# A change to a kernel

A Trainium2 kernel in Tile for eight cores. Each change is traced through the code before it is run; then its result is given, and at the end why.

## The inputs

From the reference program:

~~~python
D_MODEL = 2048
BATCH = 1
SEQ = 512
DEPTH = 1
N_META = 16
EXPAND = 2
D_MIX = EXPAND * D_MODEL
D_CONV_BR = D_MIX // 2
D_SSD = D_MIX - D_CONV_BR
SSD_HEAD_DIM = 64
SSD_HEADS = D_SSD // SSD_HEAD_DIM
SSD_GROUPS = 8
SSD_HEADS_PER_GROUP = SSD_HEADS // SSD_GROUPS
SSD_STATE = 128
SSD_CONV_WIDTH = 4
SSD_CHUNK = 128
D_XBC = D_SSD + 2 * SSD_GROUPS * SSD_STATE
CONF_WIDTH = 31
D_IN_PROJ = 3 * D_CONV_BR + D_SSD + D_XBC + SSD_HEADS
EPS = 1e-5
kernel_name = "hymba_conformer_ssd_hybrid"
_first_inputs = setup_float32
_narrow_inputs = setup_float32
~~~

The reference program's inputs, by name, type and shape, before any split over the cores:

~~~text
x: bfloat16 [1, 512, 2048]
meta_tokens: bfloat16 [16, 2048]
norm_w: bfloat16 [1, 2048]
w_in: bfloat16 [1, 2048, 12320]
conf_dw_w: bfloat16 [1, 31, 2048]
conf_dw_b: bfloat16 [1, 2048]
conf_ln_g: bfloat16 [1, 2048]
conf_ln_b: bfloat16 [1, 2048]
ssd_conv_w: bfloat16 [1, 4, 4096]
ssd_conv_b: bfloat16 [1, 4096]
dt_bias: bfloat16 [1, 32]
A_log: bfloat16 [1, 32]
D_skip: bfloat16 [1, 32]
ssd_norm_w: bfloat16 [1, 2048]
w_out: bfloat16 [1, 4096, 2048]
final_norm_w: bfloat16 [2048]
~~~

## The kernel

This version passes the check below. Parts that the changes do not touch are left out, as marked.

~~~python
from contextlib import ExitStack
import concourse.bass as bass
from concourse import mybir
from concourse.kernels.custom_comms.mesh import tile_mesh_allgather_device, tile_mesh_einops_device
from concourse.libnrt import PhysicalAddress, get_dma_mask_from_physical, logical_to_physical_core_id
ACT = mybir.ActivationFunctionType
OP = mybir.AluOpType
AX = mybir.AxisListType
BF = mybir.dt.bfloat16
F32 = mybir.dt.float32
I32 = mybir.dt.int32
EPS = 1e-5
# ... lines 13 to 27 left out
def kernel(tc, ins, outs):
    nc = tc.nc
    pe, dve, act, pool, sp = nc.tensor, nc.vector, nc.scalar, nc.gpsimd, nc.sync
# ... lines 31 to 33 left out
    with ExitStack() as st:
        cp = st.enter_context(tc.sbuf_pool(name="const", bufs=1))
        ps_mm = st.enter_context(tc.psum_pool(name="psmm", bufs=4))
        ps_tp = st.enter_context(tc.psum_pool(name="pstp", bufs=2))
        ps_sm = st.enter_context(tc.psum_pool(name="pssm", bufs=1))
        ps_s3 = st.enter_context(tc.psum_pool(name="pss3", bufs=1))
        wk = st.enter_context(tc.sbuf_pool(name="work", bufs=2))
        st.enter_context(tc.manual_schedule(engines={mybir.EngineType.PE}))
        def bank(pool_, tag, shape=(128, 512), dtype=F32):
            return pool_.tile(list(shape), dtype, tag=tag, name=tag)
        def mm_bank(shape=(128, 512), dtype=F32):
            return bank(ps_mm, "mm", shape, dtype)
        def tp_bank(shape=(128, 512), dtype=F32):
            return bank(ps_tp, "tp", shape, dtype)
        def sm_bank(shape=(128, 512), dtype=F32):
            return bank(ps_sm, "sm", shape, dtype)
        def s3_bank(shape=(128, 512), dtype=F32):
            return bank(ps_s3, "s3", shape, dtype)
        def T(name, shape, dtype=BF, tag=None):
            return cp.tile(list(shape), dtype, name=name, tag=tag or name)
        ident = T("ident", [128, 128])
        identf = T("identf", [128, 128], F32)
        tri = T("tri", [128, 128])
        su = T("su", [128, 128])
        ones = T("ones", [128, 128])
        mhalf = T("mhalf", [128, 8], F32)
        dve.memset(ones[:], 1.0)
# ... lines 61 to 66 stand in the diff
        w_gv = T("w_gv", [128, 2, 16, 256], tag="slot_a")
        w_gate, w_val = w_gv[:, 0], w_gv[:, 1]
        w_xb = T("w_xb", [128, 2, 16, 256], tag="slot_c")
        w_xs, w_bc = w_xb[:, 0], w_xb[:, 1]
        w_cs = T("w_cs", [128, 16, 256])
        w_z = T("w_z", [128, 16, 256])
        w_dt = T("w_dt", [128, 16, 4])
        w_o = T("w_o", [128, 32, 256])
        xall = T("xall", [128, 4, 2048], tag="slot_b")
        xt = [xall[:, i] for i in range(4)]
        xm = T("xm", [16, 2048])
        def load_w(t, base, parts, of=1, lo=0, n=256, mul=256, eng=sp):
            step = 16 // of
            for a in parts:
                eng.dma_start(
                    out=t[:, a * step:(a + 1) * step, lo:lo + n],
                    in_=wv[:, a * step:(a + 1) * step, bass.ds(pid * mul + base, n)],
                )
        R_DWB, R_LNG, R_LNB, R_SNW, R_DSK, R_SCX, R_SBX, R_SCB, R_SBB = 31, 32, 33, 34, 35, 36, 40, 41, 45
# ... lines 86 to 93 left out
        sp.dma_start(out=xt[0][:, 0:1024], in_=x[0, 0:128, 0:1024])
        sp.dma_start(out=xt[0][:, 1024:2048], in_=x[0, 0:128, 1024:2048])
        sp.dma_start(out=nw_r[:], in_=ins["norm_w"][0].rearrange("(k p) -> k p", p=128))
        sp.dma_start(out=xm[:], in_=meta[:, :])
        sp.dma_start(out=xt[1], in_=x[0, 128:256, :])
        load_w(w_xs, 8192, (0,), 2)
        load_w(w_z, 6144, (0,), 2)
        load_w(w_xs, 8192, (1,), 2)
        load_w(w_z, 6144, (1,), 2)
# ... lines 103 to 109 stand in the diff
            sp.dma_start(out=prow[R_SCB:R_SCB + 4, 128 * j:128 * j + 128], in_=scw_d[:, bass.ds(pid * 128 + base, 128)])
            sp.dma_start(out=prow[R_SBB:R_SBB + 1, 128 * j:128 * j + 128], in_=scb_d[:, bass.ds(pid * 128 + base, 128)])
        sp.dma_start(out=prow[0:31, :], in_=ins["conf_dw_w"][0])
        for row, src in ((R_DWB, "conf_dw_b"), (R_LNG, "conf_ln_g"), (R_LNB, "conf_ln_b"), (R_SNW, "ssd_norm_w")):
            sp.dma_start(out=prow[row:row + 1, :], in_=ins[src][:, :])
        sp.dma_start(out=prow[R_DSK:R_DSK + 1, :].rearrange("o (h d) -> o h d", d=64),
# ... lines 116 to 124 stand in the diff
        sp.dma_start(out=xres[:], in_=x[0, :, bass.ds(pid * 256, 256)].rearrange("(t p) c -> p t c", p=128))
        sp.dma_start(out=fw[:], in_=ins["final_norm_w"][:].partition_broadcast(128))
        hT = T("hT", [128, 16, 528])
        nwT = T("nwT", [128, 16], F32)
        def warm_up(n):
            warm = tp_bank()
# ... lines 131 to 147 stand in the diff
            dve.tensor_scalar(out=rs[:rows], in0=ss[:rows, 0:1], scalar1=1.0 / 2048, scalar2=EPS,
                              op0=OP.mult, op1=OP.add)
            rsqrt_cols(rs[:rows], rs[:rows], rows, 1)
            return rs
        def spread(rs, rows, nm):
            diag = wk.tile([128, 128], BF, name="diag" + nm)
# ... lines 154 to 161 stand in the diff
                k = b * per + j
                pe.matmul(pt[:, j, :], lhsT=xtile[:rows, k * 128:(k + 1) * 128],
                          rhs=diag[:rows, :rows], start=True, stop=True)
            if on_act:
                for j in range(per):
                    k = b * per + j
                    act.activation(out=hT[:, k, lo:lo + rows], in_=pt[:, j, :], func=ACT.Copy, scale=nwT[:, k:k + 1])
            else:
                dve.tensor_tensor(out=hT[:, b * per:(b + 1) * per, lo:lo + rows], in0=pt[:],
                                  in1=nwT[:, b * per:(b + 1) * per].unsqueeze(2).to_broadcast([128, per, rows]),
                                  op=OP.mult)
        def proj_steps(ps, w, c0, lo, n, plo, ks=range(16)):
            def one(k):
                pe.matmul(ps[:, plo:plo + n], lhsT=w[:, k, c0:c0 + 128], rhs=hT[:, k, lo:lo + n],
                          start=(k == 0), stop=(k == 15))
            return [lambda k=k: one(k) for k in ks]
        def run(steps, n=None):
            n = len(steps) if n is None else min(n, len(steps))
            for _ in range(n):
                steps.pop(0)()
        def proj(*a, **kw):
            run(proj_steps(*a, **kw))
        dtp = T("dtp", [128, 5, 4], F32)
        dve.memset(dtp[:], 0.0)
        draw = T("draw", [128, 5, 4], F32)
        dve.memset(draw[:], 0.0)
# ... lines 188 to 197 stand in the diff
        d0 = spread(r0, 128, "")
# ... lines 199 to 208 stand in the diff
                (w, c0), b = xg[j], xbk[j]
                if j < 2:
                    proj(b, w, c0, 0, 144, 0, ks)
                else:
                    proj(b, w, c0, 16, 128, 0, ks)
        def part(j, i):
            w, c0 = xg[j]
# ... lines 216 to 226 stand in the diff
        def dt_proj(i):
            rows, lo = (16, 0) if i == 0 else (128, 16 + 128 * (i - 1))
# ... lines 229 to 253 stand in the diff
        prm = T("prm", [128, 2, 46], F32)
        dve.tensor_copy(prm[:], pprm[:])
        dwb, lng, lnb, snw, dsk = (prm[:, :, r] for r in (R_DWB, R_LNG, R_LNB, R_SNW, R_DSK))
        xb = T("xb", [128, 4, 532])
        dve.memset(xb[:, :, 0:4], 0.0)
        xc = [T(f"xc{j}", [128, 528]) for j in range(4)]
        x3 = s3_bank((128, 4, 128))
        act_order = st.enter_context(ExitStack())
        act_order.enter_context(tc.manual_schedule(engines={mybir.EngineType.Activation}))
        a_bc = T("a_bc", [128, 4], F32)
        act.activation(out=a_bc[:], in_=alog[:], func=ACT.Exp)
        for j in range(4):
            w, c0 = xg[j]
            proj(x3[:, j, :], w, c0, 400, 128, 0)
            if j < 2:
# ... lines 269 to 274 stand in the diff
        sp_a = T("sp_a", [128, 5, 4], F32)
        dve.tensor_scalar(out=sp_a[:], in0=draw[:], scalar1=-1.0, scalar2=None, op0=OP.mult)
        dve.tensor_tensor(out=sp_a[:], in0=sp_a[:], in1=draw[:], op=OP.min)
        act.activation(out=sp_a[:], in_=sp_a[:], func=ACT.Exp)
        act.activation(out=sp_a[:], in_=sp_a[:], func=ACT.Ln, bias=1.0)
# ... lines 280 to 290 stand in the diff
        rr = []
        for c in range(4):
            r = wk.tile([128, 4, 128], BF, name="rhs", bufs=4)
# ... lines 294 to 303 stand in the diff
                pe.matmul(pw[32 * s:32 * s + 32, 8 * g:8 * g + 8], lhsT=prow[0:31, 32 * g:32 * g + 32],
                          rhs=ident[0:31, s:32:4], start=True, stop=True)
        w4c = T("w4c", [128, 64])
        act.activation(out=w4c[:], in_=pw[:], func=ACT.Copy, scale=0.5)
        w4 = T("w4", [128, 64, 32])
        pool.tensor_tensor(out=w4[:], in0=w4c[:].unsqueeze(2).to_broadcast([128, 64, 32]),
                           in1=id4[:].unsqueeze(1).to_broadcast([128, 64, 32]), op=OP.mult)
        pg = [(w_gate, 0), (w_val, 0), (w_gate, 128), (w_val, 128)]
        ub = T("ub", [128, 2, 544])
        dve.memset(ub[:, :, 0:14], 0.0)
        dve.memset(ub[:, :, 542:544], 0.0)
        u4 = T("u4", [128, 8, 540])
        gb = []
        def gv_steps(c, p3):
            steps = []
            for i in range(2):
                w, c0 = pg[2 * c + i]
                b = mm_bank((128, 400))
                gb.append(b)
                steps += proj_steps(b, w, c0, 0, 400, 0) + proj_steps(p3[:, i, :], w, c0, 400, 128, 0)
            return steps
        def gated(c, p3):
            bg, bv = gb[2 * c], gb[2 * c + 1]
            th = wk.tile([128, 528], F32, name="th")
            act.activation(out=th[:, 0:400], in_=bg[:], func=ACT.Tanh, scale=0.5)
            act.activation(out=th[:, 400:528], in_=p3[:, 0, :], func=ACT.Tanh, scale=0.5)
            dve.scalar_tensor_tensor(out=ub[:, c, 14:414], in0=th[:, 0:400], scalar=1.0, in1=bv[:],
                                     op0=OP.add, op1=OP.mult)
            dve.scalar_tensor_tensor(out=ub[:, c, 414:542], in0=th[:, 400:528], scalar=1.0, in1=p3[:, 1, :],
                                     op0=OP.add, op1=OP.mult)
            for j in range(4):
                for sft in range(4):
                    d = u4[32 * sft:32 * sft + 32, 4 * c + j, :]
                    src = ub[32 * j:32 * j + 32, c, sft:sft + 540]
# ... lines 338 to 383 stand in the diff
        M = [None] * 5
        def ssd_turn(i):
            rows, lo = (16, 0) if i == 0 else (128, 16 + 128 * (i - 1))
            pt = tp_bank((128, 3, 128), BF)
            for j in (2, 0, 1):
                pe.transpose(pt[:rows, j, :], xc[j][:, lo:lo + rows], ident[:])
            pv = pt[:rows, 0:2, :].rearrange("p c (h d) -> p (c h) d", d=64)
            dve.tensor_tensor(out=xdd[:rows, i], in0=pv,
                              in1=dtd[:rows, i, :].unsqueeze(2).to_broadcast([rows, 4, 64]), op=OP.mult)
            dve.tensor_tensor(out=xdt[:rows, i], in0=pv,
                              in1=dtp[:rows, i, :].unsqueeze(2).to_broadcast([rows, 4, 64]), op=OP.mult)
            act.copy(out=bT[:rows, i, :], in_=pt[:rows, 2, :])
        def ssd_cb(i):
            lo = 16 + 128 * (i - 1)
            pcb = sm_bank((128, 128))
            pe.matmul(pcb[:], lhsT=xc[2][:, lo:lo + 128], rhs=xc[3][:, lo:lo + 128], start=True, stop=True)
            cbm = wk.tile([128, 128], BF, name="cbm")
            dve.tensor_tensor(out=cbm[:], in0=pcb[:], in1=tri[:], op=OP.mult)
            M[i] = wk.tile([128, 4, 128], BF, name="M", bufs=4)
            dve.tensor_tensor(out=M[i][:], in0=L[i - 1][:], in1=cbm[:].unsqueeze(1).to_broadcast([128, 4, 128]),
                              op=OP.mult)
            dve.tensor_tensor(out=E[i - 1][:], in0=E[i - 1][:],
                              in1=xc[3][:, lo:lo + 128].unsqueeze(1).to_broadcast([128, 4, 128]), op=OP.mult)
        state = [None, None]
        def ssd_state(i):
            rows = 16 if i == 0 else 128
            pS = sm_bank((128, 4, 64))
            pe.matmul(pS[:].rearrange("p h d -> p (h d)"), lhsT=bT[:rows, i, :],
                      rhs=xdd[:rows, i].rearrange("p h d -> p (h d)"), start=True, stop=True)
            new = wk.tile([128, 4, 64], F32, name="state")
            if i == 0:
                dve.tensor_copy(new[:], pS[:])
            else:
                dve.tensor_tensor(out=new[:], in0=state[0][:],
                                  in1=dec[:, 1, 4 * i:4 * i + 4].unsqueeze(2).to_broadcast([128, 4, 64]),
                                  op=OP.mult)
                dve.tensor_tensor(out=new[:], in0=new[:], in1=pS[:], op=OP.add)
            nb = wk.tile([128, 4, 64], BF, name="stateb")
            dve.tensor_copy(nb[:], new[:])
            state[0], state[1] = new, nb
        def ssd_y(i):
            for h in range(4):
                o = py[h // 2][64 * (h % 2):64 * (h % 2) + 64, 128 * (i - 1):128 * i]
                pe.matmul(o, lhsT=xdt[:, i, h, :], rhs=M[i][:, h, :], start=True, stop=False)
                pe.matmul(o, lhsT=state[1][:, h, :], rhs=E[i - 1][:, h, :], start=False, stop=True)
# ... lines 429 to 479 stand in the diff
        xch = st.enter_context(ExitStack())
        cc = xch.enter_context(tc.collective(replica_groups=GROUPS, sems=5,
                                             shared_outs=[st_all[:], ys_all[:], yc_all[:]]))
        sems = cc.sems
        def gather(i, dst, src, pat="R p f -> S p R f"):
            return lambda n=cc.remote_dma_broadcast_einops(dst, src, remote_sem=sems[i], repeat=pat): cc.wait_inc(
                sems[i], n, acquire=[dst])
        uc = [T(f"uc{c}", [128, 512]) for c in range(2)]
        uq = [T(f"uq{c}", [128, 512]) for c in range(2)]
        def conv_steps(c, pc):
            def one(b):
                for j in range(4):
                    g = 4 * c + j
                    pe.matmul(pc[32 * j:32 * j + 32, :], lhsT=w4[:, 8 * g + b, :], rhs=u4[:, g, 4 * b:4 * b + 512],
                              start=(b == 0), stop=(b == 7), tile_position=(0, 32 * j))
            return [lambda b=b: one(b) for b in range(8)]
# ... lines 496 to 527 stand in the diff
                for c in range(2):
                    pe.matmul(pst[:, col + t:col + t + 1], lhsT=q[c][:, 128 * t:128 * t + 128], rhs=ones[:, 0:1],
# ... lines 530 to 545 stand in the diff
        dve.tensor_scalar(out=sm[:], in0=pst3[:], scalar1=1.0 / 2048, scalar2=None, op0=OP.mult)
        msq = T("msq", [128, 4], F32)
        dve.tensor_tensor(out=msq[:], in0=sm[:, 0:4], in1=sm[:, 0:4], op=OP.mult)
        var = T("var", [128, 4], F32)
        dve.tensor_tensor(out=var[:], in0=sm[:, 4:8], in1=msq[:], op=OP.subtract)
# ... lines 551 to 564 stand in the diff
        own = T("own", [128, 4], F32)
        hall_b = T("hall", [128, 4, 8, 129], I32, tag="slot_b")
        hall = [hall_b[:, t] for t in range(4)]
        ofin = [T(f"ofin{i}", [128, 2, 2048], tag=tg) for i, tg in enumerate(("w_cs", "w_z"))]
        po = [mm_bank((128, 256)) for _ in range(4)]
        def out_mm(t, src, half, c, first, last, off):
            for r in range(8):
                pe.matmul(po[t][:], lhsT=src[:, r, off:off + 128], rhs=w_o[:, 16 * half + 2 * r + c, :],
                          start=first and r == 0, stop=last and r == 7)
        def finish(t):
            fs = wk.tile([128, 1], F32, name="fs", bufs=4)
            fj = wk.tile([128, 7], F32, name="fj")
            dve.scalar_tensor_tensor(out=fj[:], in0=hall[t][:, 1:8, 128:129].bitcast(F32).rearrange("p r o -> p (r o)"),
                                     scalar=own[:, t:t + 1], in1=zero7[:], op0=OP.add, op1=OP.add, accum_out=fs[:])
            rsqrt_cols(fs[:], fs[:], 128, 1)
            o = ofin[t // 2][:, t % 2]
            blk = lambda a, b: (o[:, 256 * a:256 * b].rearrange("p (r c) -> p r c", c=256),
                                hall[t][:, a:b, 0:128].bitcast(BF))
            act.activation(out=o[:, 0:256], in_=hg[t][:, 0:128].bitcast(BF), func=ACT.Copy, scale=fs[:, 0:1])
            for a, b in ((1, 4), (4, 6)):
                d, sr = blk(a, b)
                dve.tensor_scalar(out=d, in0=sr, scalar1=fs[:, 0:1], scalar2=None, op0=OP.mult)
            d, sr = blk(6, 8)
# ... lines 588 to 625 stand in the diff
                else:
                    h = po[t]
                hj = wk.tile([128, 256], BF, name="hjunk")
                act.activation(out=hj[:], in_=h[:], func=ACT.Square, accum_out=hg[t][:, 128:129].bitcast(F32))
                dve.scalar_tensor_tensor(out=hg[t][:, 0:128].bitcast(BF), in0=h[:], scalar=2048.0 ** 0.5, in1=fw[:],
                                         op0=OP.mult, op1=OP.mult)
                dve.tensor_scalar(out=own[:, t:t + 1], in0=hg[t][:, 128:129].bitcast(F32), scalar1=2048 * EPS,
                                  scalar2=1.0 / 7, op0=OP.add, op1=OP.mult)
                for arm in tc.SwitchCoreId([mybir.EngineType.Pool], n=128):
                    me = arm.logical % 8
                    dst = logical_to_physical_core_id(arm.logical - me, arm.node_id_4)
                    pa = PhysicalAddress.from_phys(dst, node_id=arm.node_id_4)
                    if me:
                        cc.remote_dma(hall[t][:, me, :], hg[t][:], remote_sem=cc.sems[t], pid=pa.pnc,
                                      routing_id=pa.rid, dma_engine_mask=get_dma_mask_from_physical(int(arm) % 128, dst))
                    else:
# ... lines 642 to 644 left out
                        for r in range(1, 8):
                            src = logical_to_physical_core_id(arm.logical + r, arm.node_id_4)
                            inc += bin(get_dma_mask_from_physical(src, dst)).count("1")
# ... lines 648 to 654 left out
~~~

## The check

Each version is built for the chip and then run in the instruction-level simulator with its race detector on. The run must end, and the outputs must be finite and agree with the reference within bounds. A version can fail by a data race, a semaphore race, a deadlock, NaN or inf, wrong values, a read of memory that it has not written, or a refusal by the build. The simulator fills memory that was never written with NaN and refuses most reads of bytes that still belong to an earlier tile. Tile gives a tile its slot at its first write; tiles of one tag take their slots in the order in which the code first writes them, while other ready work may be reordered; a deadlock over slots is found when the kernel is built.

## Change 1, to the kernel above

~~~diff
--- before.py
+++ after.py
@@ -61,6 +61,11 @@
         dve.memset(mhalf[:], -0.5)
         pool.affine_select(out=ident[:], in_=ones[:], pattern=[[-1, 128]], compare_op=OP.is_equal,
                            fill=0.0, base=0, channel_multiplier=1)
+        pool.affine_select(out=tri[:], in_=ones[:], pattern=[[1, 128]], compare_op=OP.is_ge,
+                           fill=0.0, base=0, channel_multiplier=-1)
+        pool.affine_select(out=su[:], in_=ones[:], pattern=[[-1, 128]], compare_op=OP.is_gt,
+                           fill=0.0, base=0, channel_multiplier=1)
+        pool.tensor_copy(identf[:], ident[:])
         def rsqrt_cols(dst, src, rows, n):
             pool.tensor_tensor(out=dst, in0=src, in1=mhalf[:rows, :n], op=OP.pow)
         wv = w_in[0].rearrange("(k p) c -> p k c", p=128)
@@ -103,7 +108,7 @@
         sp.dma_start(out=xt[2], in_=x[0, 256:384, :])
         sp.dma_start(out=xt[3], in_=x[0, 384:512, :])
         load_w(w_dt, 12288, (0,), 1, 0, 4, 4)
-        load_w(w_bc, 10240, (0,), 1, 0, 128, 128)
+        load_w(w_gate, 2048, (0,))
         sp.dma_start(out=prow[R_SCX:R_SCX + 4, :], in_=scw_d[:, bass.ds(pid * 256, 256)])
         sp.dma_start(out=prow[R_SBX:R_SBX + 1, :], in_=scb_d[:, bass.ds(pid * 256, 256)])
         for j, base in enumerate((2048, 3072)):
@@ -116,9 +121,9 @@
                      in_=ins["D_skip"][:, :].unsqueeze(2).to_broadcast([1, 4, 64]))
         sp.dma_start(out=dtb[:], in_=ins["dt_bias"][0].partition_broadcast(128))
         sp.dma_start(out=alog[:], in_=ins["A_log"][0].partition_broadcast(128))
+        load_w(w_val, 0, (0,))
+        load_w(w_bc, 10240, (0,), 1, 0, 128, 128)
         load_w(w_bc, 11264, (0,), 1, 128, 128, 128)
-        load_w(w_gate, 2048, (0,))
-        load_w(w_val, 0, (0,))
         load_w(w_cs, 4096, (0,))
         sp.dma_start(out=w_o[:, 16:32, :], in_=wo_v[:, 16:32, :])
         sp.dma_start(out=w_o[:, 0:16, :], in_=wo_v[:, 0:16, :])
@@ -131,17 +136,17 @@
             for _ in range(n):
                 pe.matmul(warm[:], lhsT=ones[:], rhs=ones[:].unsqueeze(1).to_broadcast([128, 4, 128]),
                           start=True, stop=True)
-        warm_up(14)
-        def mean_sq(xtile, rows, split, nm):
+        def sq_act(xtile, rows, split, nm=""):
             junk = wk.tile([rows, 2048], BF, name="junk" + nm, bufs=1)
             ss = wk.tile([128, 2], F32, name="ss" + nm)
             act.activation(out=junk[:rows, 0:split], in_=xtile[:rows, 0:split], func=ACT.Square,
                            accum_out=ss[:rows, 0:1])
-            if split < 2048:
-                dve.scalar_tensor_tensor(out=junk[:rows, split:], in0=xtile[:rows, split:], scalar=1.0,
-                                         in1=xtile[:rows, split:], op0=OP.mult, op1=OP.mult,
-                                         accum_out=ss[:rows, 1:2])
-                dve.tensor_tensor(out=ss[:rows, 0:1], in0=ss[:rows, 0:1], in1=ss[:rows, 1:2], op=OP.add)
+            return ss, junk, split
+        def sq_dve(xtile, q):
+            ss, junk, split = q
+            dve.scalar_tensor_tensor(out=junk[:, split:], in0=xtile[:, split:], scalar=1.0,
+                                     in1=xtile[:, split:], op0=OP.mult, op1=OP.mult, accum_out=ss[:, 1:2])
+            dve.tensor_tensor(out=ss[:, 0:1], in0=ss[:, 0:1], in1=ss[:, 1:2], op=OP.add)
             return ss
         def root(ss, rows, nm):
             rs = wk.tile([128, 1], F32, name="rs" + nm)
@@ -154,8 +159,6 @@
             dve.tensor_scalar(out=diag[:rows, :rows], in0=ident[:rows, :rows], scalar1=rs[:rows, 0:1],
                               scalar2=None, op0=OP.mult)
             return diag
-        def norm_scale(xtile, rows, split=1152, nm=""):
-            return spread(root(mean_sq(xtile, rows, split, nm), rows, nm), rows, nm)
         def turn(xtile, diag, b, lo, rows=128, per=4, bk=None, on_act=False):
             pt = (bk or tp_bank)((128, per, rows))
             for j in range(per):
@@ -188,10 +191,14 @@
         xg = [(w_xs, 0), (w_xs, 128), (w_z, 0), (w_z, 128)]
         dve_order = st.enter_context(ExitStack())
         dve_order.enter_context(tc.manual_schedule(engines={mybir.EngineType.DVE}))
-        pnw = tp_bank((128, 16), BF)
+        dve_order.enter_context(tc.manual_schedule(engines={mybir.EngineType.Activation}))
+        warm_up(9)
+        pnw = sm_bank((128, 16), BF)
         pe.transpose(pnw[:], nw_r[:], ident[0:16, 0:16])
-        s0 = mean_sq(xt[0], 128, 1024, "")
-        sm0 = mean_sq(xm, 16, 2048, "m")
+        warm_up(6)
+        q0 = sq_act(xt[0], 128, 1024)
+        sm0, _, _ = sq_act(xm, 16, 2048, "m")
+        s0 = sq_dve(xt[0], q0)
         r0 = root(s0, 128, "")
         dve.tensor_copy(nwT[:], pnw[:])
         rm = root(sm0, 16, "m")
@@ -199,10 +206,12 @@
         turn(xt[0], d0, 0, 16)
         turn(xt[0], d0, 1, 16, on_act=True)
         dm = spread(rm, 16, "m")
+        q1 = sq_act(xt[1], 128, 1280)
         turn(xm, dm, 0, 0, 16, 16, bk=sm_bank)
+        r1 = root(sq_dve(xt[1], q1), 128, "")
         turn(xt[0], d0, 2, 16, bk=s3_bank)
         turn(xt[0], d0, 3, 16, on_act=True)
-        dve_order.close()
+        d1 = spread(r1, 128, "")
         xbk = [mm_bank((128, 400)) for _ in xg]
         def tile0(js, ks):
             for j in js:
@@ -216,11 +225,12 @@
             proj(xbk[j], w, c0, 16 + 128 * i, 128, 16 + 128 * i if j < 2 else 128 * i)
         lo8, hi8 = range(8), range(8, 16)
         tile0(range(4), lo8)
-        d1 = norm_scale(xt[1], 128, 1024)
         turn(xt[1], d1, 0, 144)
         turn(xt[1], d1, 1, 144)
         tile0((0, 1), hi8)
+        s2 = sq_dve(xt[2], sq_act(xt[2], 128, 1152))
         turn(xt[1], d1, 2, 144)
+        rn = root(s2, 128, "")
         turn(xt[1], d1, 3, 144)
         tile0((2, 3), hi8)
         pdt = sm_bank((128, 5, 4))
@@ -229,25 +239,31 @@
             for k in range(16):
                 pe.matmul(pdt[:rows, i, :], lhsT=hT[:, k, lo:lo + rows], rhs=w_dt[:, k, :],
                           start=(k == 0), stop=(k == 15))
+        dn = spread(rn, 128, "")
         for i in (1, 2):
             lo = 16 + 128 * i
-            dn = norm_scale(xt[i + 1], 128)
             for j in range(4):
                 part(j, i)
                 if j == 1:
                     turn(xt[i + 1], dn, 0, lo + 128)
                     turn(xt[i + 1], dn, 1, lo + 128)
+                    if i == 1:
+                        s3 = sq_dve(xt[3], sq_act(xt[3], 128, 1152))
                 elif j > 1:
                     turn(xt[i + 1], dn, j, lo + 128)
+                    if i == 1 and j == 2:
+                        rn = root(s3, 128, "")
                 if i == 2 and j < 3:
                     dt_proj(j)
-        pool.affine_select(out=tri[:], in_=ones[:], pattern=[[1, 128]], compare_op=OP.is_ge,
-                           fill=0.0, base=0, channel_multiplier=-1)
-        pool.affine_select(out=su[:], in_=ones[:], pattern=[[-1, 128]], compare_op=OP.is_gt,
-                           fill=0.0, base=0, channel_multiplier=1)
-        pool.tensor_copy(identf[:], ident[:])
+            if i == 1:
+                dn = spread(rn, 128, "")
+        dve_order.close()
         sel = T("sel", [64, 8], F32)
         dve.tensor_reduce(out=sel[:], in_=ident[0:64, 0:64].rearrange("p (r f) -> p f r", f=8), op=OP.add, axis=AX.X)
+        id4 = T("id4", [128, 32])
+        dve.tensor_tensor(out=id4[:], in0=ident[:, 0:32], in1=ident[:, 32:64], op=OP.add)
+        dve.tensor_tensor(out=id4[:], in0=id4[:], in1=ident[:, 64:96], op=OP.add)
+        dve.tensor_tensor(out=id4[:], in0=id4[:], in1=ident[:, 96:128], op=OP.add)
         pprm = tp_bank((128, 2, 46), BF)
         for c in range(2):
             pe.transpose(pprm[:, c, :], prow[:, 128 * c:128 * c + 128], ident[0:46, 0:46])
@@ -269,6 +285,8 @@
                 act.copy(out=xb[:, j, 4:404], in_=xbk[j][:])
                 dt_proj(3 + j)
         act.copy(out=xb[:, 0:2, 404:532], in_=x3[:, 0:2, :])
+        zr = T("zr", [128, 2, 128], F32)
+        act.copy(out=zr[:], in_=x3[:, 2:4, :])
         dtb_bc = dtb[:].unsqueeze(1)
         dve.tensor_tensor(out=draw[:16, 0:1, :], in0=pdt[:16, 0:1, :], in1=dtb_bc[:16], op=OP.add)
         dve.tensor_tensor(out=draw[:, 1:5, :], in0=pdt[:, 1:5, :], in1=dtb_bc.to_broadcast([128, 4, 4]), op=OP.add)
@@ -280,11 +298,6 @@
         dve.scalar_tensor_tensor(out=sp_a[:], in0=draw[:], scalar=0.0, in1=sp_a[:], op0=OP.max, op1=OP.add)
         dve.tensor_copy(dtp[:16, 0:1, :], sp_a[:16, 0:1, :])
         dve.tensor_copy(dtp[:, 1:5, :], sp_a[:, 1:5, :])
-        sz = [T(f"sz{c}", [128, 512]) for c in range(2)]
-        for c in range(2):
-            act.activation(out=sz[c][:, 0:384], in_=xbk[2 + c][:, 0:384], func=ACT.Silu)
-        for c in range(2):
-            act.activation(out=sz[c][:, 384:512], in_=x3[:, 2 + c, :], func=ACT.Silu)
         dAh = T("dAh", [128, 5, 4])
         dve.scalar_tensor_tensor(out=dAh[:], in0=dtp[:], scalar=-1.0,
                                  in1=a_bc[:].unsqueeze(1).to_broadcast([128, 5, 4]), op0=OP.mult, op1=OP.mult)
@@ -294,10 +307,6 @@
             dve.tensor_tensor(out=r[:], in0=tri[:].unsqueeze(1).to_broadcast([128, 4, 128]),
                               in1=dAh[:, c + 1, :].unsqueeze(2).to_broadcast([128, 4, 128]), op=OP.mult)
             rr.append(r)
-        id4 = T("id4", [128, 32])
-        dve.tensor_tensor(out=id4[:], in0=ident[:, 0:32], in1=ident[:, 32:64], op=OP.add)
-        dve.tensor_tensor(out=id4[:], in0=id4[:], in1=ident[:, 64:96], op=OP.add)
-        dve.tensor_tensor(out=id4[:], in0=id4[:], in1=ident[:, 96:128], op=OP.add)
         pw = sm_bank((128, 64))
         for g in range(8):
             for s in range(4):
@@ -338,46 +347,7 @@
                     if sft == j:
                         pool.tensor_copy(d, src)
                     else:
-                        (pool if (j + sft) % 3 == 0 else sp).dma_start(out=d, in_=src)
-        p3c = s3_bank((128, 2, 128))
-        bcb, bcs = [], []
-        for i in range(2):
-            b = mm_bank((128, 400))
-            bcb.append(b)
-            bcs.append(proj_steps(b, w_bc, 128 * i, 0, 400, 0) + proj_steps(p3c[:, i, :], w_bc, 128 * i, 400, 128, 0))
-        def bc_out(i):
-            act.copy(out=xb[:, 2 + i, 4:404], in_=bcb[i][:])
-            act.copy(out=xb[:, 2 + i, 404:532], in_=p3c[:, i, :])
-        run(bcs[0], 16)
-        pdec = sm_bank((128, 2, 20))
-        for j, lhs in enumerate((su, ones)):
-            pe.matmul(pdec[:, j, :], lhsT=lhs[:], rhs=dAh[:].rearrange("p c h -> p (c h)"), start=True, stop=True)
-        dec = T("dec", [128, 2, 20], F32)
-        act.activation(out=dec[:], in_=pdec[:], func=ACT.Exp)
-        dtd = T("dtd", [128, 5, 4], F32)
-        dve.tensor_tensor(out=dtd[:], in0=dtp[:], in1=dec[:, 0, :].rearrange("p (c h) -> p c h", h=4), op=OP.mult)
-        E = [T(f"E{c}", [128, 4, 128]) for c in range(4)]
-        L = [T(f"L{c}", [128, 4, 128]) for c in range(4)]
-        for c in range(4):
-            for lhs, dst in ((ones, E[c]), (su, L[c])):
-                pq = tp_bank()
-                pe.matmul(pq[:], lhsT=lhs[:], rhs=rr[c][:].rearrange("p h q -> p (h q)"), start=True, stop=True)
-                act.activation(out=dst[:].rearrange("p h q -> p (h q)"), in_=pq[:], func=ACT.Exp)
-                run(bcs[0] or bcs[1], 4)
-                if not bcs[0] and len(bcs[1]) == 32:
-                    bc_out(0)
-        run(bcs[1])
-        bc_out(1)
-        for j in range(4):
-            wr, br = (R_SCX, R_SBX) if j < 2 else (R_SCB, R_SBB)
-            a = wk.tile([128, 528], F32, name="cacc", bufs=4)
-            dve.tensor_scalar(out=a[:], in0=xb[:, j, 1:529], scalar1=prm[:, j % 2, wr:wr + 1], scalar2=None,
-                              op0=OP.mult)
-            for t in range(1, 4):
-                dve.scalar_tensor_tensor(out=a[:], in0=xb[:, j, 1 + t:529 + t],
-                                         scalar=prm[:, j % 2, wr + t:wr + t + 1],
-                                         in1=a[:], op0=OP.mult, op1=OP.add)
-            act.activation(out=xc[j][:], in_=a[:], func=ACT.Silu, bias=prm[:, j % 2, br:br + 1])
+                        (sp, pool, act)[(j + sft) % 3].dma_start(out=d, in_=src)
         xdt = T("xdt", [128, 5, 4, 64])
         xdd = T("xdd", [128, 5, 4, 64])
         bT = T("bT", [128, 5, 128])
@@ -429,51 +399,60 @@
         p3a = s3_bank((128, 2, 128))
         g0 = gv_steps(0, p3a)
         run(g0, 20)
-        for i in range(5):
-            ssd_turn(i)
-            run(g0, 4)
-            if i:
-                ssd_cb(i)
+        pdec = sm_bank((128, 2, 20))
+        for j, lhs in enumerate((su, ones)):
+            pe.matmul(pdec[:, j, :], lhsT=lhs[:], rhs=dAh[:].rearrange("p c h -> p (c h)"), start=True, stop=True)
+        dec = T("dec", [128, 2, 20], F32)
+        act.activation(out=dec[:], in_=pdec[:], func=ACT.Exp)
+        dtd = T("dtd", [128, 5, 4], F32)
+        dve.tensor_tensor(out=dtd[:], in0=dtp[:], in1=dec[:, 0, :].rearrange("p (c h) -> p c h", h=4), op=OP.mult)
+        E = [T(f"E{c}", [128, 4, 128]) for c in range(4)]
+        L = [T(f"L{c}", [128, 4, 128]) for c in range(4)]
+        for c in range(4):
+            for lhs, dst in ((ones, E[c]), (su, L[c])):
+                pq = tp_bank()
+                pe.matmul(pq[:], lhsT=lhs[:], rhs=rr[c][:].rearrange("p h q -> p (h q)"), start=True, stop=True)
+                act.activation(out=dst[:].rearrange("p h q -> p (h q)"), in_=pq[:], func=ACT.Exp)
                 run(g0, 4)
         run(g0)
+        sz = [T(f"sz{c}", [128, 512]) for c in range(2)]
+        for c in range(2):
+            act.activation(out=sz[c][:, 0:384], in_=xbk[2 + c][:, 0:384], func=ACT.Silu)
+        for c in range(2):
+            act.activation(out=sz[c][:, 384:512], in_=zr[:, c, :], func=ACT.Silu)
         gated(0, p3a)
-        act_order.close()
-        py = [mm_bank() for _ in range(2)]
         p3b = s3_bank((128, 2, 128))
         g1 = gv_steps(1, p3b)
-        for i in range(4):
-            ssd_state(i)
-            run(g1, 8)
-            ssd_y(i + 1)
-        v = [T(f"v{c}", [128, 512]) for c in range(2)]
-        vq = [T(f"vq{c}", [128, 512]) for c in range(2)]
-        for c in range(2):
-            t = wk.tile([128, 512], BF, name="ydk")
-            dve.scalar_tensor_tensor(out=t[:], in0=xc[c][:, 16:528], scalar=dsk[:, c:c + 1], in1=py[c][:],
-                                     op0=OP.mult, op1=OP.add)
-            dve.tensor_tensor(out=v[c][:], in0=t[:], in1=sz[c][:], op=OP.mult)
-            act.activation(out=vq[c][:], in_=v[c][:], func=ACT.Square)
-        run(g1, 24)
-        pvs = sm_bank((128, 4))
-        for t in range(4):
-            for c in range(2):
-                pe.matmul(pvs[:, t:t + 1], lhsT=vq[c][:, 128 * t:128 * t + 128], rhs=ones[:, 0:1],
-                          start=(c == 0), stop=(c == 1))
-        vr = T("vr", [128, 4], F32)
-        dve.tensor_scalar(out=vr[:], in0=pvs[:], scalar1=1.0 / 256, scalar2=EPS, op0=OP.mult, op1=OP.add)
-        rsqrt_cols(vr[:], vr[:], 128, 4)
-        vrb = T("vrb", [128, 4])
-        dve.tensor_copy(vrb[:], vr[:])
         run(g1)
         gated(1, p3b)
-        scs = []
-        def gate_steps(w, c):
-            b = mm_bank()
-            return b, proj_steps(b, w, 128 * c, 16, 512, 0)
-        def gate_out(nm, c, b, lst):
-            t = T(f"{nm}{c}", [128, 512])
-            act.activation(out=t[:], in_=b[:], func=ACT.Silu)
-            lst.append(t)
+        def conv4(j):
+            wr, br = (R_SCX, R_SBX) if j < 2 else (R_SCB, R_SBB)
+            a = wk.tile([128, 528], F32, name="cacc", bufs=2)
+            dve.tensor_scalar(out=a[:], in0=xb[:, j, 1:529], scalar1=prm[:, j % 2, wr:wr + 1], scalar2=None,
+                              op0=OP.mult)
+            for t in range(1, 4):
+                dve.scalar_tensor_tensor(out=a[:], in0=xb[:, j, 1 + t:529 + t],
+                                         scalar=prm[:, j % 2, wr + t:wr + t + 1],
+                                         in1=a[:], op0=OP.mult, op1=OP.add)
+            act.activation(out=xc[j][:], in_=a[:], func=ACT.Silu, bias=prm[:, j % 2, br:br + 1])
+        conv4(0)
+        conv4(1)
+        p3c = s3_bank((128, 2, 128))
+        bcb, bcs = [], []
+        for i in range(2):
+            b = mm_bank((128, 400))
+            bcb.append(b)
+            bcs.append(proj_steps(b, w_bc, 128 * i, 0, 400, 0) + proj_steps(p3c[:, i, :], w_bc, 128 * i, 400, 128, 0))
+        def bc_out(i):
+            act.copy(out=xb[:, 2 + i, 4:404], in_=bcb[i][:])
+            act.copy(out=xb[:, 2 + i, 404:532], in_=p3c[:, i, :])
+        run(bcs[0])
+        bc_out(0)
+        conv4(2)
+        run(bcs[1])
+        bc_out(1)
+        conv4(3)
+        act_order.close()
         st_all = T("st_all", [64, 128], F32)
         ys_all = T("ys_all", [128, 2, 8, 512], tag="slot_a")
         yc_all = T("yc_all", [128, 2, 8, 512], tag="slot_c")
@@ -496,32 +475,26 @@
         def conv_out(c, pc):
             act.activation(out=uc[c][:], in_=pc[:], func=ACT.Identity, bias=dwb[:, c:c + 1])
             act.activation(out=uq[c][:], in_=uc[c][:], func=ACT.Square)
-        pc0, pc1 = tp_bank(), tp_bank()
-        cv0 = conv_steps(0, pc0)
-        run(cv0, 4)
-        pvr = sm_bank()
-        for t in range(4):
-            pe.matmul(pvr[:, 128 * t:128 * t + 128], lhsT=vrb[:, t:t + 1].to_broadcast([128, 128]),
-                      rhs=ident[:], start=True, stop=True)
-        run(cv0)
+        def gate_steps(w, c):
+            b = mm_bank()
+            return b, proj_steps(b, w, 128 * c, 16, 512, 0)
+        scs = []
+        def gate_out(c, b):
+            t = T(f"scs{c}", [128, 512])
+            act.activation(out=t[:], in_=b[:], func=ACT.Silu)
+            scs.append(t)
+        pc0, pc1 = tp_bank(), s3_bank()
+        run(conv_steps(0, pc0))
         conv_out(0, pc0)
-        ys = T("ys", [128, 2, 2, 256])
-        ys_wait = []
-        for hf in range(2):
-            for c in range(2):
-                dve.scalar_tensor_tensor(out=ys[:, hf, c, :], in0=v[c][:, 256 * hf:256 * hf + 256],
-                                         scalar=snw[:, c:c + 1], in1=pvr[:, 256 * hf:256 * hf + 256],
-                                         op0=OP.mult, op1=OP.mult)
-        def send_ys(hf):
-            ys_wait.append(gather(1 + hf, ys_all[:, hf], ys[:, hf].rearrange("p c t -> p (c t)")))
-        send_ys(0)
-        send_ys(1)
+        run(conv_steps(1, pc1))
+        conv_out(1, pc1)
         cb0, c0s = gate_steps(w_cs, 0)
         cb1, c1s = gate_steps(w_cs, 1)
-        run(c0s, 8)
-        run(conv_steps(1, pc1))
-        conv_out(1, pc1)
-        run(c0s, 5)
+        py = [mm_bank() for _ in range(2)]
+        ssd_turn(0)
+        run(c0s, 2)
+        ssd_turn(1)
+        run(c0s, 2)
         pst = s3_bank((128, 8))
         for q, col in ((uc, 0), (uq, 4)):
             for t in range(4):
@@ -530,16 +503,21 @@
                               start=(c == 0), stop=(c == 1))
         stt = T("stt", [128, 8], F32)
         dve.tensor_copy(stt[:], pst[:])
+        ssd_cb(1)
         run(c0s, 3)
         pst2 = s3_bank((8, 128))
         pe.transpose(pst2[:], stt[:], identf[:])
         st_mine = T("st_mine", [8, 128], F32)
         dve.tensor_copy(st_mine[:], pst2[:])
-        st_wait = gather(0, st_all[:], st_mine[:], "R p f -> S (R p) f")
-        st_wait()
+        gather(0, st_all[:], st_mine[:], "R p f -> S (R p) f")()
+        for i in range(2, 5):
+            ssd_turn(i)
+            run(c0s, 2)
+            ssd_cb(i)
+            run(c0s, 1)
         run(c0s)
-        gate_out("scs", 0, cb0, scs)
-        run(c1s, 10)
+        gate_out(0, cb0)
+        ssd_state(0)
         pst3 = s3_bank((128, 8))
         pe.matmul(pst3[:], lhsT=st_all[:], rhs=sel[:], start=True, stop=True)
         sm = T("smean", [128, 8], F32)
@@ -551,14 +529,47 @@
         dve.tensor_scalar(out=var[:], in0=var[:], scalar1=0.0, scalar2=EPS, op0=OP.max, op1=OP.add)
         lr = T("lr", [128, 4], F32)
         rsqrt_cols(lr[:], var[:], 128, 4)
-        for w in ys_wait:
-            w()
         rsb = T("rsb", [128, 2, 4])
         dve.tensor_copy(rsb[:, 0, :], lr[:])
         dve.scalar_tensor_tensor(out=rsb[:, 1, :], in0=sm[:, 0:4], scalar=-1.0, in1=rsb[:, 0, :],
                                  op0=OP.mult, op1=OP.mult)
+        run(c1s, 5)
+        ssd_y(1)
+        ssd_state(1)
+        run(c1s, 3)
+        RS = []
+        for i in range(2):
+            b = tp_bank()
+            for t in range(4):
+                pe.matmul(b[:, 128 * t:128 * t + 128], lhsT=rsb[:, i, t:t + 1].to_broadcast([128, 128]),
+                          rhs=ident[:], start=True, stop=True)
+            RS.append(b)
+        ssd_y(2)
+        ssd_state(2)
+        run(c1s, 4)
+        ssd_y(3)
+        ssd_state(3)
         run(c1s)
-        gate_out("scs", 1, cb1, scs)
+        gate_out(1, cb1)
+        ssd_y(4)
+        yc_wait = []
+        for c in range(2):
+            t1 = wk.tile([128, 512], F32, name="lnt")
+            dve.tensor_tensor(out=t1[:], in0=uc[c][:], in1=RS[0][:], op=OP.mult)
+            dve.tensor_tensor(out=t1[:], in0=t1[:], in1=RS[1][:], op=OP.add)
+            s1 = wk.tile([128, 512], BF, name="lns")
+            act.activation(out=s1[:], in_=t1[:], func=ACT.Silu, scale=lng[:, c:c + 1], bias=lnb[:, c:c + 1])
+            yc = T(f"yc{c}", [128, 512])
+            dve.tensor_tensor(out=yc[:], in0=s1[:], in1=scs[c][:], op=OP.mult)
+            yc_wait.append(gather(3 + c, yc_all[:, c], yc[:]))
+        v = [T(f"v{c}", [128, 512]) for c in range(2)]
+        vq = [T(f"vq{c}", [128, 512]) for c in range(2)]
+        for c in range(2):
+            t = wk.tile([128, 512], BF, name="ydk")
+            dve.scalar_tensor_tensor(out=t[:], in0=xc[c][:, 16:528], scalar=dsk[:, c:c + 1], in1=py[c][:],
+                                     op0=OP.mult, op1=OP.add)
+            dve.tensor_tensor(out=v[c][:], in0=t[:], in1=sz[c][:], op=OP.mult)
+            act.activation(out=vq[c][:], in_=v[c][:], func=ACT.Square)
         hg = [T(f"hg{t}", [128, 129], I32) for t in range(4)]
         zero7 = T("zero7", [128, 7], F32)
         dve.memset(zero7[:], 0.0)
@@ -588,38 +599,45 @@
             act.activation(out=d, in_=sr, func=ACT.Copy, scale=fs[:, 0:1])
             for lo, hi in (((0, 1024), (1024, 2048)) if t == 3 else ((0, 2048),)):
                 sp.dma_start(out=out[0, 128 * t:128 * t + 128, lo:hi], in_=o[:, lo:hi])
-        def ssd_half(t):
+        def conv_half(c, ts):
+            for t in ts:
+                out_mm(t, yc_all[:, c], 0, c, c == 0, False, 128 * t)
+        yc_wait[0]()
+        conv_half(0, range(2))
+        pvs = sm_bank((128, 4))
+        for t in range(4):
             for c in range(2):
-                out_mm(t, ys_all[:, t // 2], 1, c, c == 0, False, 256 * c + 128 * (t % 2))
-        ssd_half(0)
-        RS = []
-        for i in range(2):
-            b = tp_bank()
-            for t in range(4):
-                pe.matmul(b[:, 128 * t:128 * t + 128], lhsT=rsb[:, i, t:t + 1].to_broadcast([128, 128]),
-                          rhs=ident[:], start=True, stop=True)
-            RS.append(b)
-        yc_wait = []
-        for c in range(2):
-            t1 = wk.tile([128, 512], F32, name="lnt")
-            dve.tensor_tensor(out=t1[:], in0=uc[c][:], in1=RS[0][:], op=OP.mult)
-            dve.tensor_tensor(out=t1[:], in0=t1[:], in1=RS[1][:], op=OP.add)
-            s1 = wk.tile([128, 512], BF, name="lns")
-            act.activation(out=s1[:], in_=t1[:], func=ACT.Silu, scale=lng[:, c:c + 1], bias=lnb[:, c:c + 1])
-            yc = T(f"yc{c}", [128, 512])
-            dve.tensor_tensor(out=yc[:], in0=s1[:], in1=scs[c][:], op=OP.mult)
-            yc_wait.append(gather(3 + c, yc_all[:, c], yc[:]))
-        for w in yc_wait:
+                pe.matmul(pvs[:, t:t + 1], lhsT=vq[c][:, 128 * t:128 * t + 128], rhs=ones[:, 0:1],
+                          start=(c == 0), stop=(c == 1))
+        vr = T("vr", [128, 4], F32)
+        dve.tensor_scalar(out=vr[:], in0=pvs[:], scalar1=1.0 / 256, scalar2=EPS, op0=OP.mult, op1=OP.add)
+        rsqrt_cols(vr[:], vr[:], 128, 4)
+        vrb = T("vrb", [128, 4])
+        dve.tensor_copy(vrb[:], vr[:])
+        conv_half(0, range(2, 4))
+        pvr = sm_bank()
+        for t in range(4):
+            pe.matmul(pvr[:, 128 * t:128 * t + 128], lhsT=vrb[:, t:t + 1].to_broadcast([128, 128]),
+                      rhs=ident[:], start=True, stop=True)
+        ys = T("ys", [128, 2, 2, 256])
+        ys_wait = []
+        for hf in range(2):
+            for c in range(2):
+                dve.scalar_tensor_tensor(out=ys[:, hf, c, :], in0=v[c][:, 256 * hf:256 * hf + 256],
+                                         scalar=snw[:, c:c + 1], in1=pvr[:, 256 * hf:256 * hf + 256],
+                                         op0=OP.mult, op1=OP.mult)
+            ys_wait.append(gather(1 + hf, ys_all[:, hf], ys[:, hf].rearrange("p c t -> p (c t)")))
+        yc_wait[1]()
+        for w in ys_wait:
             w()
         xch.close()
-        for t in range(1, 4):
-            ssd_half(t)
+        conv_half(1, range(4))
         pe.matmul(po[3][:], lhsT=ident[:], rhs=xres[:, 3, :], start=False, stop=False)
         st.enter_context(tc.manual_schedule(engines={mybir.EngineType.DVE, mybir.EngineType.Activation}))
         with tc.collective(replica_groups=GROUPS, shared_outs=[hall_b[:]], sems=4) as cc:
             for t in range(4):
                 for c in range(2):
-                    out_mm(t, yc_all[:, c], 0, c, False, c == 1, 128 * t)
+                    out_mm(t, ys_all[:, t // 2], 1, c, False, c == 1, 256 * c + 128 * (t % 2))
                 if t < 3:
                     h = wk.tile([128, 256], F32, name="hres")
                     dve.tensor_tensor(out=h[:], in0=po[t][:], in1=xres[:, t, :], op=OP.add)
~~~

### Trace

1. The diff in order.
 - `tri`, `su`, `identf` move to the top of the Pool stream.
 - The `w_gate`, `w_val` and `w_bc` loads swap places on SP.
 - `mean_sq` splits into `sq_act`/`sq_dve`. Activation joins the manual order, `pnw` moves to `sm`, and warm-ups become 9 and 6.
 - `q1`, `d1`, `s2`, `s3`, `rn`, `dn` move earlier; `id4` moves up.
 - New `zr` [128,2,128] F32; `sz` moves after `g0`.
 - u4 DMAs rotate over sp, pool, act.
 - Gate/value projections now precede the B/C projection; `cacc` goes from 4 slots to 2; `act_order` closes later.
 - `pc1` moves from `tp` to `s3`. The SSD steps interleave with `c0s`/`c1s` inside `xch`.
 - `yc` is gathered before `ys`; `po` starts with the conv half and ends with the SSD half.

2. Early constants. `tri` and `su` read `ones`, written by `dve.memset(ones[:], 1.0)` above. `identf` copies `ident` after its `affine_select`. All are SBUF operands on Pool, written before any reader. Closed.

3. Norm helpers. `sq_act` writes `junk[:, 0:split]` and `ss[:, 0:1]`; `sq_dve` writes the rest and `ss[:, 1:2]`, then adds. For `xm` the split is 2048, and `root` reads only `ss[:16, 0:1]`. No unwritten byte is read.
 Can `junk` (bufs=1) lock under two manual orders? Its tiles come in the order q0, q1, xt[2], xt[3]. ACT's q1 write needs q0's DVE op, `s0 = sq_dve(xt[0], q0)`, which comes before it and needs nothing from q1. The xt[2] square needs `sq_dve(xt[1], q1)`, also earlier; xt[3] needs `s2`, earlier. No cycle.

4. `diag` and `rs` have two slots. The diagonals are d0, d1, dn(xt[2]), dn(xt[3]). The third needs d0's last matmul, `turn(xt[0], d0, 3, ...)`, earlier on PE. The fourth needs d1's, `turn(xt[1], d1, 3, 144)`, also earlier. In the loop, i=1 uses dn for xt[2]. `s3` is made at j=1 and `rn` at j=2, and `if i == 1: dn = spread(rn...)` follows the last turn at j=3. So i=2 uses xt[3]'s diagonal with `xt[i + 1]` = xt[3]. Values match.

5. Early PSUM. `sm` (one slot) takes pnw, the xm turn, then pdt. DVE's `tensor_copy(nwT...)` frees pnw and stands before turn(xt[0],0), which needs nwT, and before the xm turn. DVE evacuates the xm turn before pdt. ACT order is: squares of xt[0] and xm, turn 1 copies, q1, turn 3 copies. Turn 1 needs d0 from DVE, which needs only the first ACT square. `s3` takes turn 2, then x3. Closed.

6. Does xbk[2]/xbk[3], now read late, collide in `mm` (4 slots)? First writes run xbk0–3 (slots 0–3), gb0, gb1, gb2, gb3, bcb0, bcb1, cb0, cb1, py0, py1, po0–3.
 - gb0/gb1 need xbk0/1, freed by `act.copy(out=xb[:, j, 4:404]...)`.
 - gb2/gb3 need xbk2/3, freed by the `sz` Silus. Those stand before `gated(0, p3a)` in ACT order, and everything ahead of them (w4c, dec, the eight Exps) depends on PE work before g1.
 - bcb0/1 need gb0/1, freed by `gated(0)`.
 - cb0/cb1 need gb2/3, freed by `gated(1)`.
 - py0/py1 need bcb0/1, freed by `bc_out`.
 - po0/po1 need cb0/cb1, freed by `gate_out`; po2/po3 need py, read for `v` before those writes.
 `run(c1s, 5)` writes cb1 before `ssd_y(1)` writes py, so the order holds.

7. `s3` (one slot): x3, p3a, p3b, p3c, pc1, pst, pst2, pst3. x3's columns 2:4 would be lost to p3a, but `act.copy(out=zr[:], in_=x3[:, 2:4, :])` saves them and `sz[c][:, 384:512]` reads `zr[:, c, :]`. p3b waits for gated(0), p3c for gated(1), pc1 for `bc_out(1)`, pst for `conv_out(1, pc1)`. Each release precedes its waiter. pc1 is 512 F32, exactly one bank. p3c[:,1] starts a group after p3c[:,0] is finished. The PSUM page of the Trainium skill says `first_mm` clears bits and not data, so the finished half survives; the same-tile bank dependency orders PE against the ACT copy.

8. `tp` (two slots): eight pq tiles, pc0, five ssd_turn tiles, RS0, RS1. ACT empties each pq; g0 steps lie between: 20 + 8*4 = 52, then 12 of 64. pc0 is freed by conv_out(0). Both RS tiles stay held until the `lnt` operations, but no `tp` tile is written after them (pvr uses `sm`). Closed.

9. `sm` later: pdt, pw, pdec, pcb 1–4, pS 0–3, pvs, pvr. Each has a DVE or ACT reader before the next writer, with no reader depending on a later matmul. pw is freed by `w4c`, ahead of `dec` on ACT.

10. SSD data. `dec`, `dtd`, E and L are defined before `ssd_turn(0)`, and xc[0..3] before `act_order.close()`. States: ssd_state(0), y(1), state(1), y(2), state(2), y(3), state(3), y(4), so y(i) always reads `state[1]` of i-1. M has four slots for four tiles. c0s: 2+2+3+3*(2+1) = 16; c1s: 5+3+4+4 = 16. The two `cacc` slots: conv4(2) needs conv4(0)'s Silu, ahead of bc_out(0) on ACT.

11. u4 on the ACT queue: `(sp, pool, act)[(j + sft) % 3].dma_start`. ACT then waits for DVE's `ub`, which needs only the tanhs before it and PE banks. Columns sft:sft+540 reach 543 of 544, all written by memsets and gated. ACT is a permitted HWDGE issuer according to the DMA page of the Trainium skill. No cycle.

12. Shared buffers. ys_all sits on slot_a (w_gv), yc_all on slot_c (w_xb). The last w_gv read is in `run(g1)`, the last w_bc read in `run(bcs[1])`, both ahead of `xch`. Peers' writes are covered as `shared_outs`.

13. Semaphores: 0 for st, 3 and 4 for yc, 1 and 2 for ys; five distinct, each with one wait. `yc_wait[0]()` stands before ys is sent. Could cores block each other? Every core issues both yc gathers before that wait, and they need only the st wait, itself preceded by its own send. All cores run the same order. PE reads `yc_all[:, 0]` while `yc_all[:, 1]` may still arrive: disjoint bytes, acquired separately. `xch.close()` follows all five waits.

14. Output sums. `conv_half(0)` has first=True, so start at c=0, r=0 for each t in its own bank. `conv_half(1)` and the xres matmul neither start nor stop. The SSD half ends with `c == 1`, r=7. w_o index 16*half + 2r + c keeps half 0 for yc and half 1 for ys; the offset `256 * c + 128 * (t % 2)` matches the ys layout. Nothing is counted twice.

15. Space: zr adds 1024 bytes per partition; cacc gives back 2*528*4 = 4224. Net smaller.

16. No fault survives. The riskiest access is the late Silu read of xbk[2]/xbk[3] and of x3's z columns while g0 and g1 claim banks. The slot order in step 6 and the `zr` copy close it. Some doubt remains about the early acquire of half of yc_all and the left-out builder behaviour of collectives. The forecast is a pass.

Verdict before the run: it passes the check (chance of passing: 83 in 100).

### Result

The version passed the check.

## Why change 1 passed

A near version deadlocked:

~~~text
concourse.bass_interp.DeadlockException: Deadlock detected!
Tile ys_all_1106 (needed by I-1109, InstRemoteDMABroadcastHostgenTriggerAnt from kernel.py::453) is waiting for a slot of tag 'slot_a' of pool 'const' (bufs=1); all of that tag's slots are held by w_gv_133.
Tile yc_all_1107 (needed by I-1109, InstRemoteDMABroadcastHostgenTriggerAnt from kernel.py::453) is waiting for a slot of tag 'slot_c' of pool 'const' (bufs=1); all of that tag's slots are held by w_xb_134.
Tile s3_812 (needed by I-831, InstMatmult from kernel.py::178) is waiting for a slot of tag 's3' (without tag= or offset=, a tile's tag is its name) of pool 'pss3' (bufs=1); all of that tag's slots are held by s3_644.
[cut]
~~~

From that version to this one:

~~~diff
--- before.py
+++ after.py
@@ -286,4 +286,6 @@
                 dt_proj(3 + j)
         act.copy(out=xb[:, 0:2, 404:532], in_=x3[:, 0:2, :])
+        zr = T("zr", [128, 2, 128], F32)
+        act.copy(out=zr[:], in_=x3[:, 2:4, :])
         dtb_bc = dtb[:].unsqueeze(1)
         dve.tensor_tensor(out=draw[:16, 0:1, :], in0=pdt[:16, 0:1, :], in1=dtb_bc[:16], op=OP.add)
@@ -339,7 +341,12 @@
             dve.scalar_tensor_tensor(out=ub[:, c, 414:542], in0=th[:, 400:528], scalar=1.0, in1=p3[:, 1, :],
                                      op0=OP.add, op1=OP.mult)
-            for sft, eng in enumerate((sp, pool, act, sp)):
-                eng.dma_start(out=u4[32 * sft:32 * sft + 32, 4 * c:4 * c + 4, :],
-                              in_=ub[:, c, sft:sft + 540].rearrange("(j p) f -> p j f", p=32))
+            for j in range(4):
+                for sft in range(4):
+                    d = u4[32 * sft:32 * sft + 32, 4 * c + j, :]
+                    src = ub[32 * j:32 * j + 32, c, sft:sft + 540]
+                    if sft == j:
+                        pool.tensor_copy(d, src)
+                    else:
+                        (sp, pool, act)[(j + sft) % 3].dma_start(out=d, in_=src)
         xdt = T("xdt", [128, 5, 4, 64])
         xdd = T("xdd", [128, 5, 4, 64])
@@ -413,5 +420,5 @@
             act.activation(out=sz[c][:, 0:384], in_=xbk[2 + c][:, 0:384], func=ACT.Silu)
         for c in range(2):
-            act.activation(out=sz[c][:, 384:512], in_=x3[:, 2 + c, :], func=ACT.Silu)
+            act.activation(out=sz[c][:, 384:512], in_=zr[:, c, :], func=ACT.Silu)
         gated(0, p3a)
         p3b = s3_bank((128, 2, 128))
@@ -421,5 +428,5 @@
         def conv4(j):
             wr, br = (R_SCX, R_SBX) if j < 2 else (R_SCB, R_SBB)
-            a = wk.tile([128, 528], F32, name="cacc", bufs=4)
+            a = wk.tile([128, 528], F32, name="cacc", bufs=2)
             dve.tensor_scalar(out=a[:], in0=xb[:, j, 1:529], scalar1=prm[:, j % 2, wr:wr + 1], scalar2=None,
                               op0=OP.mult)
~~~

The place most likely to break is the single slot of tag `s3`. `x3` holds it, and `p3a` takes it at its first write, the seventeenth step of `run(g0, 20)` (16 steps of `b` come first).

In this version `act.copy(out=zr[:], in_=x3[:, 2:4, :])` is the last read of `x3`. On Activation it stands before the work that depends on `p3a`, so the slot is free in time; the late Silu reads `zr[:, c, :]`.

The near version has no `zr`, and its Silu reads `x3[:, 2 + c, :]`. Under manual order that Silu stands behind `act.activation(out=dec[:], in_=pdec[:], func=ACT.Exp)`. `pdec` is written on TensorE after the 20 steps, and the seventeenth needs the slot that the Silu alone would release. That is a cycle. The message says that `s3_812`, needed by the matmul I-831, waits for a slot held by `s3_644`; line 178 is the matmul of `proj_steps`, and the hand-over from `x3` to `p3a` is the only one of tag `s3` whose release the differing lines change, so these are `p3a` and `x3`.

The `slot_a` and `slot_c` lines follow from it: the gather tiles wait for `w_gv_133` and `w_xb_134`, whose last reads, in `run(g1)` and `run(bcs[1])`, lie behind the stuck matmul.

The deciding rule comes from the statement of the check and the message: a tile takes its slot at its first write, and a slot cycle is found when the kernel is built. The pass does not settle a run on a chip (not run).

The trace in hindsight. The forecast was right. Step 7 decided it: it names the clash between `x3`'s columns 2:4 and `p3a`, and the `zr` copy that removes it. Its "would be lost to p3a" is false: Tile withholds the slot until the last read of `x3`, so without `zr` the build deadlocks through `dec`, as the near version did, and no data is overwritten.

Step 5 is false in "which needs only the first ACT square". On the manually ordered DVE, `d0` stands behind `rm = root(sm0, 16, "m")`, so it needs both squares, xt[0] and xm, and the `pnw` transpose. Both squares precede turn 1 on Activation, so its conclusion holds.

Step 12's "covered as `shared_outs`" rested on unseen builder behaviour. Step 16's doubts about the half acquire of `yc_all` and about the collectives are settled for the simulator by the pass.

To carry over. When a PSUM tile's last read moves later on a manually ordered engine, check that nothing ahead of that read needs the next tile of the same one-slot tag, and if so look for an earlier copy that frees the slot.
